# A change to a kernel

A Trainium2 kernel in raw Bass. Each change is traced through the code before it is run; then its result is given, and at the end why.

## The inputs

From the reference program:

~~~python
D_MODEL = 1024
BATCH = 1
SEQ = 1024
DEPTH = 2
N_MIXERS = 2
PLE_DIM = 256
ROPE_THETA = 10000.0
NORM_EPS = 1e-6
Q_BLOCK = 128
MLA_HEADS = 8
MLA_Q_RANK = 256
MLA_KV_RANK = 256
MLA_NOPE_DIM = 128
MLA_ROPE_DIM = 64
MLA_V_DIM = 128
MLA_WIDTH = MLA_HEADS * MLA_V_DIM
MLA_SPLITS = [MLA_Q_RANK, MLA_Q_RANK + MLA_KV_RANK, MLA_Q_RANK + MLA_KV_RANK + MLA_ROPE_DIM]
MLA_IN = MLA_Q_RANK + MLA_KV_RANK + MLA_ROPE_DIM + MLA_WIDTH
DSA_HEADS = 8
DSA_KV_HEADS = 2
DSA_HEAD_DIM = 128
DSA_WIDTH = DSA_HEADS * DSA_HEAD_DIM
IDX_HEADS = 8
IDX_DIM = 64
TOPK_MAX = 256
DSA_SIZES = [DSA_WIDTH, DSA_KV_HEADS * DSA_HEAD_DIM, DSA_KV_HEADS * DSA_HEAD_DIM,
             IDX_HEADS * IDX_DIM, IDX_DIM, IDX_HEADS, DSA_WIDTH]
DSA_SPLITS = [int(v) for v in np.cumsum(DSA_SIZES)[:-1]]
DSA_IN = int(sum(DSA_SIZES))
N_MLA_LAYERS = (DEPTH + 1) // 2
N_DSA_LAYERS = DEPTH // 2
kernel_name = "hybrid_mla_dsa_gated_ple"
_drawn_inputs = setup_inputs
def setup_inputs(seed: int = 0) -> dict:
    key = jax.random.key(seed)
    ks = jax.random.split(key, 20)
    def w(k, shape, fan_in):
        return jax.random.normal(k, shape, jnp.float32) * (fan_in ** -0.5)
    def gain(k, shape):
        return 1.0 + 0.02 * jax.random.normal(k, shape, jnp.float32)
    x = jax.random.normal(ks[0], (BATCH, SEQ, D_MODEL), jnp.float32)
    p = jax.random.normal(ks[1], (DEPTH, BATCH, SEQ, PLE_DIM), jnp.float32)
    offset = jax.random.randint(ks[2], (BATCH, 1), 0, 1024, dtype=jnp.int32)
    positions = jnp.arange(SEQ, dtype=jnp.int32)[None, :] + offset
    return {
        "x": x,
        "p": p,
        "positions": positions,
        "norm_in": gain(ks[3], (DEPTH, D_MODEL)),
        "mla_w_in": w(ks[4], (N_MLA_LAYERS, D_MODEL, MLA_IN), D_MODEL),
        "mla_q_norm": gain(ks[5], (N_MLA_LAYERS, MLA_Q_RANK)),
        "mla_kv_norm": gain(ks[6], (N_MLA_LAYERS, MLA_KV_RANK)),
        "mla_w_uq": w(ks[7], (N_MLA_LAYERS, MLA_Q_RANK, MLA_HEADS * (MLA_NOPE_DIM + MLA_ROPE_DIM)), MLA_Q_RANK),
        "mla_w_uk": w(ks[8], (N_MLA_LAYERS, MLA_KV_RANK, MLA_HEADS, MLA_NOPE_DIM), MLA_KV_RANK),
        "mla_w_uv": w(ks[9], (N_MLA_LAYERS, MLA_KV_RANK, MLA_HEADS, MLA_V_DIM), MLA_KV_RANK),
        "mla_w_out": w(ks[10], (N_MLA_LAYERS, MLA_WIDTH, D_MODEL), MLA_WIDTH),
        "dsa_w_in": w(ks[11], (N_DSA_LAYERS, D_MODEL, DSA_IN), D_MODEL),
        "dsa_w_out": w(ks[12], (N_DSA_LAYERS, DSA_WIDTH, D_MODEL), DSA_WIDTH),
        "ple_w_proj": w(ks[13], (DEPTH, PLE_DIM, D_MODEL), PLE_DIM),
        "ple_norm": gain(ks[14], (DEPTH, D_MODEL)),
        "ple_w_gate": w(ks[15], (DEPTH, D_MODEL, D_MODEL), D_MODEL),
        "final_norm": gain(ks[16], (D_MODEL,)),
    }
def setup_inputs(seed=0):
    import zlib
    import numpy as np
    out = dict(_drawn_inputs(seed))
    spreads = {}
    factors = {'norm_in': 8.0,
     'mla_q_norm': 8.0,
     'mla_kv_norm': 8.0,
     'ple_norm': 78.048,
     'final_norm': 23.399}
    for name, (base, spread) in spreads.items():
        noise = np.random.default_rng([zlib.crc32(name.encode()), seed]).standard_normal(out[name].shape)
        drawn = base * np.exp(spread * noise) if base else spread * noise
        out[name] = __import__('jax').numpy.asarray(drawn.astype(out[name].dtype))
    for name, factor in factors.items():
        out[name] = (out[name] * factor).astype(out[name].dtype)
    return out
~~~

## The kernel

This version passes the check below. Parts that the changes do not touch are left out, as marked.

~~~python
from contextlib import ExitStack
import numpy as np
import concourse.bass as bass
from concourse import mybir
ALU = mybir.AluOpType
ACT = mybir.ActivationFunctionType
F32 = mybir.dt.float32
F32R = mybir.dt.float32r
U32 = mybir.dt.uint32
I32 = mybir.dt.int32
AX_X = mybir.AxisListType.X
P = 128
S = 1024
D = 1024
T = S // P
KD = D // P
CW = 512
HEADS = 8
RANK = 256
NOPE, ROPE_D = 128, 64
# ... lines 21 to 30 left out
PLE = 256
EPS = 1e-6
# ... lines 33 to 38 left out
ACT_TILES = [5, 6, 7]
# ... lines 40 to 47 left out
FIRST_AT = {3: 0, 4: 1, 5: 2, 6: 3, 7: 4}
# ... lines 49 to 66 left out
CHUNKS = [(lay, i) + c for lay in (0, 1) for i, c in enumerate(SEQ[lay])]
# ... lines 68 to 79 left out
def plan():
    steps, now = [], {n: 0 for n in DMA_SEMS + PLAIN_SEMS}
    bank_free = {b: [] for b in range(8)}
# ... lines 83 to 85 left out
    def add(kind, incs=None, ring=None, jobs=0, freed=None, wide=False, **kw):
        s = Step()
        s.kind, s.before = kind, dict(now)
        for n, k in (incs or {}).items():
            now[n] += k * (16 if n in DMA_SEMS else 1)
        s.after = dict(now)
        s.n = dict(kw)
        s.banks, s.free = [], []
        for j in range(jobs):
            if wide:
                first = (ring_at[ring] + 1) // 2 * 2 % 4
                ring_at[ring] = first + 2
                first += 4 if ring == "B" else 0
                banks = [first, first + 1]
            else:
                banks = [ring_at[ring] % 4 + (4 if ring == "B" else 0)]
                ring_at[ring] += 1
            need = {}
            for b in banks:
                for n, v in bank_free[b]:
                    need[n] = max(need.get(n, 0), v)
            s.banks.append(banks[0])
            s.free.append(sorted(need.items()))
            for b in banks:
                bank_free[b] = [(n, s.before[n] + j + 1) for n in freed]
        steps.append(s)
        return s
    def w(chunk, d, shared=False):
        lay, i, name, src, c0, n, buf = chunk
# ... lines 115 to 154 left out
    def split4(src, slot, ready, cols=CW, **kw):
# ... lines 156 to 159 left out
    def next_chunk(lay, i):
        at = [c[:2] for c in CHUNKS].index((lay, i)) + 1
# ... lines 162 to 165 left out
        s.banks, s.free = [wo_banks[t]], [[]]
# ... lines 167 to 170 left out
        bank_free[s.banks[0]] = [("xadd", now["xadd"] + t + 1)]
        wo_banks[t] = s.banks[0]
    def og_early(lay, t, more=False):
# ... lines 174 to 204 left out
    def z_chunk(lay, i, base, prefetch=True, extra=None):
# ... lines 206 to 219 left out
    def rope_job(lay, i, job, slot, extra_inc=None, **kw):
# ... lines 221 to 256 left out
    c_job(4, ring="B", group=None, parts=x_parts[1], tok=second_sums)
# ... lines 258 to 277 left out
        elif k in (4, 5):
# ... lines 279 to 341 left out
    z_chunk(0, 3, CW, prefetch=False, extra=z0_extra)
    att = {"n": 0}
    order = [6, 7, 0, 1, 4, 5, 2, 3]
    def s_step(lay, h, qb, q_ready, first=False, z_done=None, masks=0):
# ... lines 346 to 349 left out
        return dict(lay=lay, ps=n % 3, qb=qb, bank=s.banks[0], nb=s.after["nb"])
    def e_step(args):
        return add("E", {"ex": 1, "pn": 1}, **args).after["pn"]
    def t_step(lay, h, qb, pn, ps):
        jobs = qb // 4 + 1
# ... lines 355 to 436 left out
    def tail(lay, wo0, last_gain, pa_reader):
# ... lines 438 to 446 left out
        def xin(t, j):
            return add("xin", {"xin%d" % (n[0] % 2): 1}, lay=lay, t=t, j=j, slot=n[0] % 2,
                       wait_add=(now["xadd"] - 1) if n[0] >= 2 else None, rows_free=rows_free,
                       x2=now["x2_st"])
        p_at = {}
        def p_load(k):
            if k < 2 * T:
                slot = k % 2
                p_at[k] = add("p_load", {"p_ld%d" % slot: 1}, lay=lay, t=k % T, slot=slot,
                              reader=read_by["pst%d" % slot]).after["p_ld%d" % slot]
        for j in range(2):
            prev = None
            for t in range(T):
# ... lines 460 to 470 left out
                s = proj(lay, wo0 + j, t, ["xadd"], {"xadd": 1}, slot=slot, xin=x.after["xin%d" % slot], j=j, begun=begun,
                         heads=[d for d in range(KD) if begun is None or d not in begun_heads(lay, t)])
                if j == 1:
                    if prev:
                        norm_b(prev[0], 0, prev[1])
                    a = norm_a(t, 0, ("xadd", s.after["xadd"]), g1)
# ... lines 477 to 482 left out
        for j in range(2):
            prev = None
            for t in range(T):
                p_load(n + 1)
                if next_chunk(lay, gj + j):
                    w(next_chunk(lay, gj + j), t)
                    if j == 1:
                        w(next_chunk(1, 0), t)
                pslot = n % 2
                pt = add("p_split", {"hi": 1, "lo": 1}, lay=lay, t=t, slot=pslot, p_ld=p_at[n],
                         pp_done=now["b_full"])
# ... lines 494 to 500 stand in the diff
                    norm_b(last_rows[0], 0, last_rows[1])
                n += 1
                if j == 1 and lay == 0:
                    if prev:
                        norm_b(prev[0], 0, prev[1])
                    add("save_x", {"x2_st": 1}, t=t, ready=q.after["xadd"])
                    a = norm_a(t, 0, ("xadd", q.after["xadd"]), g2)
                    prev = (t, a.after["xn"])
                if j == 0 and t == T - 1 and lay == 1:
                    add("half_final", {"sq": 1, "grown": 1}, ready=q.after["xadd"], gain=g2)
                if j == 1 and lay == 1:
# ... lines 512 to 517 stand in the diff
            add("store_out", {"out_st": 2}, t=T - 1, fin=fin)
        read_by["G"] = ("xn", now["xn"])
        return prev
    cs = add("cs_load", {"cs_ld": 1}, pn=now["b_full"])
    last_rows = tail(0, 4, "in1", ("lo", now["lo"]))
    turn = [0]
    def next_ring():
        turn[0] += 1
        return "BA"[turn[0] % 2]
    def idx_scores(t, heads):
        keys = (t + 1) * P
        for h in heads:
            add("idx", {"b_full": 1, "relu": 1, "sc": 1}, ring=next_ring(), jobs=1, freed=["relu"],
# ... lines 531 to 535 left out
    def qi_job(t, ring="A"):
        rot[t] = rope_job(1, 1, t, t % 2, cs=cs.after["cs_ld"], stack_read=stack_read.get(t - 2), ring=ring,
                          x2=now["x2_st"]).after["rot"]
    def qi_split(t, ring="B"):
        ld = "qi_ld%d" % (t % 2)
        s = add("qi_split", {"b_full": 1, "hi": 1, "lo": 1, ld: 4}, ring=ring, jobs=1, freed=["lo"], slot=t % 2, rot=rot[t])
        stack_read[t] = s.after["hi"]
        qi_ready[t] = s.after[ld]
    def kv_job(t, ring="A"):
        slot = t % 2
        rope_job(1, 2, t, slot, extra_inc={"st%d" % slot: 1, "vcopy": 1}, st_before=now["st%d" % slot], ring=ring)
    def kv_weights(*rows):
        for d in rows:
# ... lines 549 to 579 left out
    def search_begin():
        if bits:
            first = not now["cand"]
            st = add("bit", {"cand": 1 if first else 0, "tally": len(ACT_TILES)}, bit=bits.pop(0), first=first)
# ... lines 584 to 597 left out
    for i in (3, 4):
        for t in range(T):
            ahead(next_chunk(1, i), t)
            slot = t % 2
            st = search_begin()
# ... lines 603 to 650 left out
    z_chunk(1, 6, CW, prefetch=False, extra=z_extra)
# ... lines 652 to 725 left out
    tail(1, 7, "final", ("lo", now["lo"]))
    return steps, now
def build(nc, x, x_t, in_cols, p, positions, norm_in, w_in0, q_norm, kv_norm, w_uq, w_uk, w_uv, w_out0, w_in1, w_out1,
# ... lines 729 to 732 left out
    gains = {"in0": norm_in[0:1, :], "in1": norm_in[1:2, :], "ple0": ple_norm[0:1, :], "ple1": ple_norm[1:2, :],
             "final": final_norm}
    with ExitStack() as ctx:
# ... lines 736 to 738 left out
        ring = [sb("ring_hi", 2 * KD * CW, F32R), sb("ring_lo", 2 * KD * CW, F32R)]
        kpe = [sb("kpe_hi", S, F32R), sb("kpe_lo", S, F32R)]
        head_w = [sb("head_w_hi", 1024, F32R), sb("head_w_lo", 1024, F32R)]
        p_t = [sb("p_t_hi", PLE, F32R), sb("p_t_lo", PLE, F32R)]
        ones_r = sb("ones_r", P, F32R)
        gcol = sb("gcol", KD)
        xr = sb("xr", T * D)
        raw = sb("raw", RAW_SLOTS * CW)
        p0 = sb("p0", 1024)
        p1 = sb("p1", 1024)
# ... lines 749 to 753 left out
        small = sb("small", 128)
        pos_i = sb("pos_i", T, I32)
        frq = sb("frq", NFREQ)
        wis = sb("wis", T * IDX_HEADS)
        bits_u = sb("bits_u", 6 * SPREAD, U32)
        psum = ctx.enter_context(nc.psum_tensor("psum", [P, 8 * CW], F32))
        sem = {n: ctx.enter_context(nc.semaphore(n)) for n in DMA_SEMS + PLAIN_SEMS}
        z_dram = [nc.dram_tensor("z_scratch%d" % l, [D, S], F32, kind="Internal").ap() for l in range(2)]
        x2_dram = nc.dram_tensor("x2_scratch", [S, D], F32, kind="Internal").ap()
        q_dram = nc.dram_tensor("q_scratch", [S, D], F32, kind="Internal").ap()
        kv_dram = nc.dram_tensor("kv_scratch", [S, CW], F32, kind="Internal").ap()
        pe_dram = nc.dram_tensor("pe_scratch", [P, HEADS, S], F32, kind="Internal").ap()
        cs_dram = nc.dram_tensor("cs_scratch", [P, 1024], F32, kind="Internal").ap()
        ms = small[:, 0:8]
        mean = small[:, 8:16]
# ... lines 769 to 774 stand in the diff
        posf = small[:, 40:48]
        nb, sm, ri = small[:, 51:54], small[:, 54:57], small[:, 57:60]
        cnt = small[:, 64:64 + SPREAD]
        need = small[:, 72:72 + SPREAD]
        most = small[:, 88:88 + SPREAD]
        u_bits, u_mask, u_cand, u_inc, u_minus, u_next = (bits_u[:, k * SPREAD:(k + 1) * SPREAD] for k in range(6))
        rows = [p0, p1, cs]
        def stack_at(t):
            return p1[:] if t % 2 == 0 else xr[:, 2 * D:3 * D]
        def turned_at(t):
            return t2[:] if t % 2 == 0 else xr[:, 3 * D:4 * D]
        def bank(b, n=CW):
            return psum[:, b * CW:b * CW + n]
# ... lines 788 to 791 left out
        def landing(g):
            if g in FIRST_AT:
                at = FIRST_AT[g] + 1 if FIRST_AT[g] == 4 else FIRST_AT[g]
                return (cs, gz, t2)[at // 2][:, at % 2 * CW:(at % 2 + 1) * CW]
            return raw[:, g % RAW_SLOTS * CW:(g % RAW_SLOTS + 1) * CW]
        def x_at(d, half):
            return xr[:, d * S + half * CW:d * S + (half + 1) * CW]
        def sq_acc(half):
            return p0[:, half * CW:(half + 1) * CW]
        def sq_slot(half, d):
            k = half * (KD - 1) + d - 1
            return p1[:, k % 2 * CW:(k % 2 + 1) * CW]
        def key_rows(job):
            return xr[:, (4 + job) * D + CW:(5 + job) * D]
        def low_keys(job):
            at = CW + job * 4 * ROPE_D
            return p0[:, at:at + 4 * ROPE_D].rearrange("p (t c) -> p t c", t=4)
        def rs_row(half):
            return xr[:, half * D + CW:(half + 1) * D]
        def w_at(part, buf, d, c0, n):
            if buf == SMALL:
                return head_w[part][:, d * P + c0:d * P + c0 + n]
            at = (buf * KD + d) * CW + c0
            return ring[part][:, at:at + n]
        CT0 = KD * CW
        PT0, V0, Q0, K0, PE0 = 0, 3072, 5120, 6144, 7168
        def pt_at(part, buf, kt, c0, n):
            at = PT0 + buf * 2048 + kt * 256 + c0
            return act[part][:, at:at + n]
        def pt_tiles(part, buf, qb, kt, kts):
            at = PT0 + buf * 2048 + kt * 256
            return act[part][:, at:at + kts * 256].rearrange("p (k c) -> p k c", c=256)[
# ... lines 824 to 826 left out
        def kT1(part, g, c0, n):
            at = (4 + c0 // CW) * S + g * CW + c0 % CW
            return act[part][:, at:at + n]
        def v1(part, g, c0, n):
            at = (6 + c0 // CW) * S + g * CW + c0 % CW
# ... lines 832 to 859 left out
        def side_at(t):
            at = 51 * P if t >= 5 else 59 * P
# ... lines 862 to 896 left out
        def scores_in(b, keys):
            at = b * CW + key_room(keys)
            return psum[:, at:at + keys]
        def keys_of(part, g, c0, n):
            if c0 // CW == (c0 + n - 1) // CW:
                return kT1(part, g, c0, n)
            at, turn = 4 * S + g * CW + c0, S - (CW - P)
# ... lines 904 to 906 left out
        def _(sp):
            for s in steps:
# ... lines 909 to 936 left out
                                         ).then_inc(sem["qi_ld%d" % n["slot"]], 16)
# ... lines 938 to 981 left out
                    sp.wait_ge(sem["b_full"], n["pn"])
                    sp.wait_ge(sem["cs_st"], 16)
                    sp.dma_start(cs[:], cs_dram).then_inc(sem["cs_ld"], 16)
                elif k == "z_last":
                    sp.wait_ge(sem["z_last"], 1)
                    sp.dma_start(z_dram[1][D - P:D, CW:2 * CW], late_gate()[0]).then_inc(sem["z_st1"], 16)
# ... lines 988 to 992 left out
                                 gate_rows(s)).then_inc(sem["z_st%d" % n["slot"]], 16)
                elif k == "proj" and n["name"] in ("q", "kv"):
# ... lines 995 to 1000 left out
                    sp.dma_start(dst, p1[:, n["slot"] * CW:(n["slot"] + 1) * CW]).then_inc(sem["st%d" % n["slot"]], 16)
# ... lines 1002 to 1006 left out
                    sp.dma_start(gz[:], z_dram[n["lay"]][h * P:(h + 1) * P, :]).then_inc(sem["z_ld"], 16)
                elif k == "xin":
                    sp.wait_ge(sem["b_full"], n["rows_free"])
                    if n["wait_add"] is not None:
                        sp.wait_ge(sem["xadd"], n["wait_add"])
# ... lines 1012 to 1016 left out
                                 src[t * P:(t + 1) * P, j * CW:(j + 1) * CW]).then_inc(sem["xin%d" % n["slot"]], 16)
# ... lines 1018 to 1022 left out
                                 ).then_inc(sem["p_ld%d" % n["slot"]], 16)
                elif k == "save_x":
                    sp.wait_ge(sem["xadd"], n["ready"])
                    t = n["t"]
                    sp.dma_start(x2_dram[t * P:(t + 1) * P, :], xr[:, t * D:(t + 1) * D]).then_inc(sem["x2_st"], 16)
# ... lines 1028 to 1042 left out
                elif k == "store_out" and n["t"] == T - 1:
                    t = n["t"]
                    sp.wait_ge(sem["fin_early"], 1)
                    sp.dma_start(out[t * P:(t + 1) * P, 0:CW], xr[:, t * D:t * D + CW]).then_inc(sem["out_st"], 16)
                    sp.wait_ge(sem["fin"], n["fin"])
                    sp.dma_start(out[t * P:(t + 1) * P, CW:D], xr[:, t * D + CW:(t + 1) * D]).then_inc(sem["out_st"], 16)
                elif k == "store_out":
                    sp.wait_ge(sem["fin"], n["fin"])
                    t = n["t"]
                    sp.dma_start(out[t * P:(t + 1) * P, :], xr[:, t * D:(t + 1) * D]).then_inc(sem["out_st"], 16)
            sp.wait_ge(sem["out_st"], total["out_st"])
        @block.gpsimd
        def _(pool):
            chain = [0]
            def linked(ins):
                chain[0] += 1
                ins.then_inc(sem["pool_chain"], 1)
                pool.wait_ge(sem["pool_chain"], chain[0])
            for s in steps:
# ... lines 1062 to 1103 left out
                elif k == "E":
                    row = rows[n["ps"]][:, 0:(n["qb"] + 1) * P]
                    pool.wait_ge(sem["ex"], s.after["ex"])
                    one_over = ri[:, n["ps"]:n["ps"] + 1]
                    linked(nc.gpsimd.tensor_tensor(one_over, sm[:, n["ps"]:n["ps"] + 1], minus_one, ALU.pow))
                    nc.gpsimd.tensor_scalar(row, row, one_over, 1.0, ALU.mult, ALU.mult).then_inc(sem["pn"], 1)
                elif k == "pool_mask":
                    pool.wait_ge(sem["found"], s.before["found"])
                    pool.wait_ge(sem["a_full"], n["a_full"])
                    nc.gpsimd.tensor_scalar(mask_at(n["t"]), score_at(n["t"]), -1.0, -NEG,
                                            ALU.add, ALU.mult).then_inc(sem["mask"], 1)
# ... lines 1115 to 1125 stand in the diff
                    c = 4 * n["half"]
                    pool.wait_ge(sem["tok_ms"], s.after["tok_ms"])
                    linked(nc.gpsimd.tensor_scalar(mean[:, c:c + 4], ms[:, c:c + 4], 1.0 / D, EPS, ALU.mult, ALU.add))
                    for t in range(c, c + 4, 2):
                        last = nc.gpsimd.tensor_tensor(rs[:, t:t + 2], mean[:, t:t + 2], minus_half, ALU.pow)
                    last.then_inc(sem["tok_rs"], 1)
                elif k == "proj" and n["name"] == "c":
                    c = 2 * n["slot"]
                    pool.wait_ge(sem["sq"], s.after["sq"])
                    linked(nc.gpsimd.tensor_scalar(lat_mean[:, c:c + 2], lat_ms[:, c:c + 2], 1.0 / RANK, EPS,
                                                   ALU.mult, ALU.add))
                    linked(nc.gpsimd.tensor_tensor(lat_rs[:, c:c + 2], lat_mean[:, c:c + 2], minus_half, ALU.pow))
                    t = n["job"]
                    nc.gpsimd.tensor_scalar(lat_rs[:, c:c + 2], lat_rs[:, c:c + 2], rs[:, t:t + 1], 1.0,
                                            ALU.mult, ALU.mult).then_inc(sem["rstd"], 1)
        @block.scalar
        def _(act_e):
            def split_hi(s, j, dst, src):
                act_e.wait_ge(sem["b_full"], s.before["b_full"] + j + 1)
                nc.scalar.activation(dst, src, ACT.Copy).then_inc(sem["hi"], 1)
            for s in steps:
                k, n = s.kind, s.n
                if k == "half_final":
# ... lines 1149 to 1158 stand in the diff
                    half = xr[:, t * D:t * D + CW]
                    nc.scalar.activation(half, half, ACT.Copy, scale=rs[:, t:t + 1]).then_inc(sem["fin_early"], 1)
                elif k in ("norm_a", "final"):
                    t = n["t"]
                    act_e.wait_ge(sem[n["ready"][0]] if k == "norm_a" else sem["xadd"],
                                  n["ready"][1] if k == "norm_a" else n["ready"])
                    dst = rows[n["slot"] if k == "norm_a" else 0]
                    nc.scalar.activation(dst[:], xr[:, t * D:(t + 1) * D], ACT.Square,
                                         accum_out=ms[:, t:t + 1]).then_inc(sem["sq"], 1)
# ... lines 1168 to 1173 left out
                elif k == "x_square":
                    d, half = n["d"], n["half"]
                    if d and s.before["xacc"] >= 2:
                        act_e.wait_ge(sem["xacc"], s.before["xacc"] - 1)
                    nc.scalar.activation(sq_slot(half, d) if d else sq_acc(half), x_at(d, half),
                                         ACT.Square).then_inc(sem["xsq"], 1)
                elif k == "dg":
                    act_e.wait_ge(sem["tok_rs"], 2)
                    for t in range(T):
# ... lines 1183 to 1185 left out
                elif k == "rb":
                    for j in range(2):
                        act_e.wait_ge(sem["b_full"], s.before["b_full"] + j + 1)
# ... lines 1189 to 1206 left out
                elif k == "qi_split":
                    ld = "qi_ld%d" % n["slot"]
                    if s.before[ld]:
                        act_e.wait_ge(sem[ld], s.before[ld])
# ... lines 1211 to 1217 left out
                    act_e.wait_ge(sem["b_full"], s.after["b_full"])
                    nc.scalar.activation(low_keys(n["job"]), in4(bank(s.banks[0]))[:, :, ROPE_D:2 * ROPE_D],
                                         ACT.Copy).then_inc(sem["k_low"], 1)
                elif k == "pe_split":
                    stored = "pe_st%d" % (n["t"] % 2)
                    if s.before[stored]:
                        act_e.wait_ge(sem[stored], s.before[stored])
                    act_e.wait_ge(sem["b_full"], s.after["b_full"])
                    nc.scalar.activation(turned_at(n["t"])[:, 0:CW].bitcast(F32R), bank(s.banks[0]), ACT.Copy,
                                         scale=MLA_SCALE).then_inc(sem["hi"], 1)
                elif k == "bit":
                    act_e.wait_ge(sem["cand"], s.after["cand"])
                    act_e.wait_ge(sem["lo"], s.before["lo"])
                    for t in ACT_TILES:
                        i = SEARCH.index(t)
                        if s.before["tally"] or t != ACT_TILES[0]:
                            act_e.wait_ge(sem["tally"], s.before["tally"] + ACT_TILES.index(t))
                        nc.scalar.activation(bank(6, (t + 1) * P), score_at(t), ACT.Sign,
                                             bias=u_cand.bitcast(F32)[:, i:i + 1], scale=-1.0,
                                             accum_out=cnt[:, i:i + 1]).then_inc(sem["tally"], 1)
                elif k == "silu_room":
                    act_e.wait_ge(sem["rot"], n["rot"])
                elif k == "sel":
# ... lines 1241 to 1245 left out
                    nc.scalar.activation(side_at(t), score_at(t), ACT.Sign, bias=u_cand.bitcast(F32)[:, i:i + 1],
                                         scale=-1.0, accum_out=cnt[:, i:i + 1]).then_inc(sem["sgn"], 1)
                elif k == "proj":
                    name, b = n["name"], s.banks[0]
                    if name == "z":
                        slot = n["slot"]
                        if n["lay"] == 0:
                            at = gz[:, slot * CW:(slot + 1) * CW]
                            act_e.wait_ge(sem["zr"], s.after["zr"])
                            nc.scalar.activation(at, at, ACT.Silu).then_inc(sem["zs"], 1)
                        else:
# ... lines 1257 to 1262 left out
                            if s.before["z_st%d" % slot]:
                                act_e.wait_ge(sem["z_st%d" % slot], s.before["z_st%d" % slot])
                            nc.scalar.activation(gate_rows(s), bank(b), ACT.Silu).then_inc(sem["zs"], 1)
                    elif name == "kiwi":
                        act_e.wait_ge(sem["a_full"], s.after["a_full"])
                        act_e.wait_ge(sem["xn"], s.before["xn"])
                        nc.scalar.activation(gz[:, n["slot"] * CW:(n["slot"] + 1) * CW], bank(b),
                                             ACT.Copy).then_inc(sem["fk"], 1)
                    elif name == "c":
# ... lines 1272 to 1275 left out
                        if t in (2, 3):
                            act_e.wait_ge(sem["sq"], 2 * (t - 1))
                        for r in range(2):
                            c = (t if t >= 2 else t + 2) * D + CW + r * RANK
                            nc.scalar.activation(xr[:, c:c + RANK], bank(b)[:, r * RANK:(r + 1) * RANK], ACT.Square,
                                                 scale=rs[:, t:t + 1],
                                                 accum_out=lat_ms[:, 2 * n["slot"] + r:2 * n["slot"] + r + 1]).then_inc(sem["sq"], 1)
                    elif name == "gate":
                        act_e.wait_ge(sem["a_full"], s.after["a_full"])
                        act_e.wait_ge(sem["xadd"], n["wait_add"])
                        nc.scalar.activation(p1[:, n["slot"] * CW:(n["slot"] + 1) * CW], bank(b),
                                             ACT.Sigmoid).then_inc(sem["sg"], 1)
                    elif name == "kv":
                        act_e.wait_ge(sem["a_full"], s.after["a_full"])
                        if n["st_before"]:
                            act_e.wait_ge(sem["st%d" % n["slot"]], n["st_before"])
                        c = n["slot"] * CW + 256
                        nc.scalar.activation(p1[:, c:c + 256], bank(b)[:, 256:512], ACT.Copy).then_inc(sem["vcopy"], 1)
                elif k == "p_split":
                    act_e.wait_ge(sem["p_ld%d" % n["slot"]], n["p_ld"])
                    act_e.wait_ge(sem["b_full"], n["pp_done"])
                    nc.scalar.activation(p_t[0][:], t2[:, n["slot"] * PLE:(n["slot"] + 1) * PLE],
                                         ACT.Copy).then_inc(sem["hi"], 1)
                elif k == "hproj":
                    b, j, name = s.banks[0], n["j"], n["name"]
                    at = {"q": Q0, "k": K0, "v": V0}[name]
                    act_e.wait_ge(sem["b_full"], s.after["b_full"])
# ... lines 1303 to 1307 left out
                    act_e.wait_ge(sem["b_full"], s.after["b_full"])
# ... lines 1309 to 1318 left out
                elif k == "E":
                    ps, keys = n["ps"], (n["qb"] + 1) * P
                    act_e.wait_ge(sem["nb"], n["nb"])
                    nc.scalar.activation(rows[ps][:, 0:keys], rows[ps][:, 0:keys], ACT.Exp, bias=nb[:, ps:ps + 1],
                                         scale=-1.0,
                                         accum_out=sm[:, ps:ps + 1]).then_inc(sem["ex"], 1)
# ... lines 1325 to 1331 left out
                    act_e.wait_ge(sem["b_full"], n["act_free"])
# ... lines 1333 to 1342 left out
        def _(dve):
            chain = [0]
            def linked(ins):
                chain[0] += 1
                ins.then_inc(sem["dve_chain"], 1)
                dve.wait_ge(sem["dve_chain"], chain[0])
            def split_lo(s, j, dst, src, hi):
                dve.wait_ge(sem["hi"], s.before["hi"] + j + 1)
                nc.vector.tensor_tensor(dst, src, hi.bitcast(F32), ALU.subtract).then_inc(sem["lo"], 1)
            def rotate(s, src, groups, half, c_ap, s_ap, dsts):
                pa = p0[:, 0:2 * groups * half].rearrange("p (g u e) -> p g u e", u=2, e=half)
                pb = src
                if s.before["rot"]:
                    dve.wait_ge(sem["rot"], s.before["rot"])
                nc.vector.tensor_tensor(pa, src, c_ap, ALU.mult)
                nc.vector.tensor_tensor(pb, src, s_ap, ALU.mult).then_inc(sem["rot_in"], 1)
# ... lines 1359 to 1371 left out
            for s in steps:
                k, n = s.kind, s.n
                if k == "x_split":
                    d, half = n["d"], n["half"]
                    dve.wait_ge(sem["hi"], s.after["hi"])
                    nc.vector.scalar_tensor_tensor(act_at(1, d, half * CW, CW), x_at(d, half), gcol[:, d:d + 1],
                                                   act_at(0, d, half * CW, CW).bitcast(F32),
                                                   ALU.mult, ALU.subtract).then_inc(sem["lo"], 1)
                elif k == "x_square" and n["d"]:
                    half, d = n["half"], n["d"]
                    dve.wait_ge(sem["xsq"], s.after["xsq"])
                    if s.before["xacc"]:
                        dve.wait_ge(sem["xacc"], s.before["xacc"])
# ... lines 1385 to 1387 left out
                    dve.wait_ge(sem["b_full"], s.after["b_full"])
                    nc.vector.tensor_copy(ms[:, c:c + 4], bank(s.banks[0], 4)).then_inc(sem["tok_ms"], 1)
                elif k == "dg":
                    dve.wait_ge(sem["dg_hi"], 1)
                    for t in range(T):
                        at = slice(t * P, (t + 1) * P)
# ... lines 1394 to 1396 left out
                elif k == "norm_a":
# ... lines 1398 to 1400 left out
                    nc.vector.scalar_tensor_tensor(rows[slot][:], xr[:, t * D:(t + 1) * D], rs[:, t:t + 1], gz[:],
                                                   ALU.mult, ALU.mult).then_inc(sem["xn"], 1)
# ... lines 1403 to 1413 left out
                elif k == "half_final":
                    dve.wait_ge(sem["sq"], s.after["sq"])
                    dve.wait_ge(sem["gain"], n["gain"])
                    half = xr[:, (T - 1) * D:(T - 1) * D + CW]
                    nc.vector.tensor_tensor(half, half, gz[:, 0:CW], ALU.mult).then_inc(sem["grown"], 1)
                elif k == "final":
# ... lines 1420 to 1424 left out
                    nc.vector.scalar_tensor_tensor(rw, rw, rs[:, t:t + 1], gz[:, c:D], ALU.mult, ALU.mult).then_inc(sem["fin"], 1)
# ... lines 1426 to 1432 left out
                elif k == "qi_split":
                    parts = qi_parts(n["slot"])
# ... lines 1435 to 1454 left out
                    dve.wait_ge(sem["b_full"], n["full"])
# ... lines 1456 to 1459 left out
                elif k == "pe_split":
                    both = turned_at(n["t"])
                    dve.wait_ge(sem["hi"], s.after["hi"])
                    nc.vector.scalar_tensor_tensor(both[:, CW:2 * CW].bitcast(F32R), bank(s.banks[0]), MLA_SCALE, both[:, 0:CW],
                                                   ALU.mult, ALU.subtract).then_inc(sem["lo"], 1)
                elif k == "proj":
                    name, b = n["name"], s.banks[0]
                    if name == "z" and n["lay"] == 0:
                        slot = n["slot"]
                        dve.wait_ge(sem["a_full"], s.after["a_full"])
                        if s.before["z_st%d" % slot]:
                            dve.wait_ge(sem["z_st%d" % slot], s.before["z_st%d" % slot])
                        nc.vector.tensor_tensor(gz[:, slot * CW:(slot + 1) * CW], bank(b), rs_row(n["half"]),
                                                ALU.mult).then_inc(sem["zr"], 1)
                    elif name == "kpe":
# ... lines 1475 to 1477 left out
                        nc.vector.tensor_tensor(key_rows(slot), bank(b), rs_row(n["half"]),
                                                ALU.mult).then_inc(sem["fk"], 1)
                    elif name in ("qi", "kv", "q"):
                        dve.wait_ge(sem["a_full"], s.after["a_full"])
                        slot, job = n["slot"], n["job"]
                        st = p1[:, slot * CW:(slot + 1) * CW]
# ... lines 1484 to 1491 left out
                        else:
# ... lines 1493 to 1495 left out
                            if n["st_before"]:
                                dve.wait_ge(sem["st%d" % slot], n["st_before"])
                            rotate(s, bank(b, g * HD).rearrange("p (g u e) -> p g u e", u=2, e=HALF), g, HALF,
                                   trig_tile(cos_all, job, 1, g), trig_tile(sin_all, job, 1, g),
                                   [st[:, 0:g * HD].rearrange("p (g u e) -> p g u e", u=2, e=HALF)])
                    elif name == "c":
                        dve.wait_ge(sem["rstd"], s.after["rstd"])
                        dve.wait_ge(sem["lat_ld"], 32)
                        for r in range(2):
                            c = n["job"] * D + r * RANK
                            last = nc.vector.scalar_tensor_tensor(
                                xr[:, c:c + RANK], bank(b)[:, r * RANK:(r + 1) * RANK],
                                lat_rs[:, 2 * n["slot"] + r:2 * n["slot"] + r + 1], t2[:, r * RANK:(r + 1) * RANK],
                                ALU.mult, ALU.mult)
                        last.then_inc(sem["xn"], 1)
                    elif name == "wo":
                        dve.wait_ge(sem["a_full"], s.after["a_full"])
                        dve.wait_ge(sem["xin%d" % n["slot"]], n["xin"])
                        c = n["job"] * D + n["j"] * CW
                        nc.vector.tensor_tensor(xr[:, c:c + CW], bank(b), p1[:, n["slot"] * CW:(n["slot"] + 1) * CW],
                                                ALU.add).then_inc(sem["xadd"], 1)
                elif k == "key_back":
                    b, job = s.banks[0], n["job"]
                    dve.wait_ge(sem["b_full"], s.after["b_full"])
# ... lines 1520 to 1525 left out
                    else:
                        nc.vector.tensor_scalar(
                            wis[:].rearrange("p (t h) -> p t h", h=IDX_HEADS)[:, 4 * job:4 * job + 4, :],
                            v[:, :, IDX_DIM:IDX_DIM + IDX_HEADS], W_IDX_SCALE, None, ALU.mult).then_inc(sem["widx"], 1)
                    dup = (p1, t2)[n["lay"]][:, job * CW:(job + 1) * CW].rearrange(
                        "p (t r u e) -> p t r u e", t=4, r=2, u=2)
                    rotate(s, v[:, :, 0:64].rearrange("p t (u e) -> p t u e", u=2), 4, 32,
                           trig_tiles(cos_all, 4 * job), trig_tiles(sin_all, 4 * job),
# ... lines 1534 to 1545 stand in the diff
                    b, j, name = s.banks[0], n["j"], n["name"]
                    at = {"q": Q0, "k": K0, "v": V0}[name]
                    if name == "q":
                        dve.wait_ge(sem["hi"], s.after["hi"])
                        nc.vector.scalar_tensor_tensor(region(1, at, j * CW, CW), bank(b), MLA_SCALE,
                                                       region(0, at, j * CW, CW).bitcast(F32),
                                                       ALU.mult, ALU.subtract).then_inc(sem["lo"], 1)
                    else:
                        split_lo(s, 0, region(1, at, j * CW, CW), bank(b), region(0, at, j * CW, CW))
                elif k == "idx":
                    t = n["t"]
                    dst = score_at(t)
                    dve.wait_ge(sem["widx"], s.before["widx"])
                    h, k = n["h"], s.before["sc"]
# ... lines 1560 to 1566 left out
                    if h == 0:
                        nc.vector.tensor_scalar(dst, src, wcol, None, ALU.mult).then_inc(sem["sc"], 1)
                    else:
                        nc.vector.scalar_tensor_tensor(dst, src, wcol, dst, ALU.mult, ALU.add).then_inc(sem["sc"], 1)
# ... lines 1571 to 1574 left out
                elif k == "bit":
# ... lines 1576 to 1583 left out
                    for i, t in enumerate(SEARCH):
                        if t not in ACT_TILES:
                            linked(nc.vector.tensor_scalar(gz[:, 0:(t + 1) * P], score_at(t), cand[:, i:i + 1], 0.0,
                                                           ALU.is_lt, ALU.add, accum_out=cnt[:, i:i + 1]))
# ... lines 1588 to 1628 left out
                elif k == "sel":
# ... lines 1630 to 1633 left out
                    if s.before["found"]:
                        dve.wait_ge(sem["found"], s.before["found"])
# ... lines 1636 to 1642 left out
                elif k == "z_grown":
                    grown = late_gate()[1]
                    dve.wait_ge(sem["zs"], n["ready"])
# ... lines 1646 to 1650 left out
                elif k == "z_last":
                    gate, grown = late_gate()
                    dve.wait_ge(sem["z_grown"], 5)
                    nc.vector.tensor_tensor(gate, gate, grown, ALU.mult).then_inc(sem["z_last"], 1)
                elif k == "mask_first":
                    t = n["t"]
                    dve.wait_ge(sem["found"], s.before["found"])
                    linked(nc.vector.tensor_scalar(mask_first(t), score_at(t), -1.0, -NEG, ALU.add, ALU.mult))
                elif k == "mask":
                    t = n["t"]
                    dve.wait_ge(sem["found"], s.before["found"])
# ... lines 1662 to 1686 left out
                elif k == "T":
                    for j, b in enumerate(s.banks):
                        kts = min(4, n["qb"] + 1 - 4 * j)
                        parts = [pt_tiles(part, n["pbuf"], n["qb"], 4 * j, kts) for part in range(2)]
                        split_lo(s, j, parts[1], in4(bank(b, kts * P)), parts[0])
                elif k == "PV":
                    h, g = n["h"], n["g"]
                    dve.wait_ge(sem["b_full"], s.after["b_full"])
                    dve.wait_ge(sem["z_ld"], n["z_ld"])
                    dst = xr[:].rearrange("p (t c) -> p t c", c=D)[:, 2 * g:2 * g + 2, h * P:(h + 1) * P]
                    nc.vector.tensor_tensor(dst, in4(bank(s.banks[0], 256)), in4(gz[:, g * 256:(g + 1) * 256]),
                                            ALU.mult).then_inc(sem["og"], 1)
                elif k == "og_split":
                    t = n["t"]
                    for i, run in enumerate(OG_RUNS(n["heads"])):
                        a, b = run[0], run[-1] + 1
                        dve.wait_ge(sem["hi"], s.before["hi"] + i + 1)
# ... lines 1704 to 1710 left out
        def _(pe):
            def product(dst, lhs, rhs, start, stop):
                nc.tensor.matmul(dst, lhs(1), rhs(0), start=start, stop=False)
                nc.tensor.matmul(dst, lhs(0), rhs(1), start=False, stop=False)
                return nc.tensor.matmul(dst, lhs(0), rhs(0), start=False, stop=stop)
            def bank_free(s, j=0):
                for name, v in s.free[j]:
                    pe.wait_ge(sem[name], v)
# ... lines 1719 to 1726 left out
                last.then_inc(sem["b_full"], 1)
# ... lines 1728 to 1730 left out
            for s in steps:
# ... lines 1732 to 1739 left out
                        last.then_inc(sem["b_full"], 1)
# ... lines 1741 to 1749 left out
                        last.then_inc(sem["b_full"], 1)
                elif k == "split4":
                    pe.wait_ge(sem[n["ready"][0]], n["ready"][1])
# ... lines 1753 to 1760 left out
                    last.then_inc(sem["b_full"], 1)
# ... lines 1762 to 1767 left out
                    last.then_inc(sem["b_full"], 1)
# ... lines 1769 to 1774 left out
                    last.then_inc(sem["b_full"], 1)
# ... lines 1776 to 1784 left out
                    last.then_inc(sem["b_full"], 1)
# ... lines 1786 to 1791 left out
                    last.then_inc(sem["b_full"], 1)
                elif k == "wo_head":
                    pe.wait_ge(sem["lo"], n["ready"])
# ... lines 1795 to 1799 left out
                elif k == "proj":
                    name, b, buf = n["name"], s.banks[0], n["buf"]
                    if name == "c" and n["group"]:
                        if n["job"]:
                            continue
                        for d in range(KD):
                            pe.wait_ge(sem["lo"], n["parts"][d])
# ... lines 1807 to 1809 left out
                            for one_of in n["group"]:
                                if d == 0:
                                    bank_free(one_of)
                                t = one_of.n["job"]
                                last = product(bank(one_of.banks[0]), lambda part: act_at(part, d, t * P, P),
# ... lines 1815 to 1818 left out
                    bank_free(s)
                    if not n["parts"]:
                        pe.wait_ge(sem["lo"], n["act"])
                    if n["half"] is not None:
                        half, m = n["half"], n["job"] % 4 if name == "z" else 0
                        for d in range(KD):
# ... lines 1825 to 1830 left out
                            last = product(bank(b), lambda part: w_at(part, buf, d, m * P, P),
                                           lambda part: act_at(part, d, half * CW, CW), d == 0, d == KD - 1)
                    elif name == "wo":
                        t = n["job"]
                        for d in n["heads"]:
                            pe.wait_ge(sem[n["w_ready"][d][0]], n["w_ready"][d][1])
                            last = product(bank(b), lambda part: act_at(part, d, t * P, P),
                                           lambda part: w_at(part, buf, d, 0, CW),
                                           n["begun"] is None and d == n["heads"][0], d == n["heads"][-1])
                    else:
                        t = n["job"]
                        for d in range(KD):
                            pe.wait_ge(sem[n["w_ready"][d][0]], n["w_ready"][d][1])
                            if n["parts"]:
                                pe.wait_ge(sem["lo"], n["parts"][d])
                                if d == KD - 2:
                                    token_sums(n["tok"])
                            last = product(bank(b), lambda part: act_at(part, d, t * P, P),
                                           lambda part: w_at(part, buf, d, 0, CW), d == 0, d == KD - 1)
                    last.then_inc(sem["a_full"], 1)
                elif k == "pp":
                    pe.wait_ge(sem["lo"], n["ready"])
# ... lines 1853 to 1862 stand in the diff
                    pe.wait_ge(sem["lo"], n["c_ready"])
                    bank_free(s)
                    if name in ("q", "k"):
                        off, step, lat = {"q": (0, 128, 0), "k": (512, 128, 2)}[name]
                        for r in range(2):
                            last = product(bank(b), lambda part: head_w[part][:, off + r * step:off + r * step + P],
                                           lambda part: ring[part][:, CT0 + (lat + r) * S + j * CW:CT0 + (lat + r) * S + (j + 1) * CW],
                                           r == 0, r == 1)
                    else:
                        for i in range(2):
                            kt = 2 * j + i
                            for r in range(2):
                                last = product(bank(b)[:, i * 256:(i + 1) * 256],
                                               lambda part: ring[part][:, CT0 + (2 + r) * S + kt * P:CT0 + (2 + r) * S + (kt + 1) * P],
                                               lambda part: p_t[part][:] if r == 0 else head_w[part][:, 768:1024],
                                               r == 0, r == 1)
                    last.then_inc(sem["b_full"], 1)
                elif k == "idx":
# ... lines 1881 to 1883 left out
                    bank_free(s)
# ... lines 1885 to 1889 left out
                    last.then_inc(sem["b_full"], 1)
                elif k == "S":
                    lay, qb = n["lay"], n["qb"]
                    pe.wait_ge(sem["lo"], n["q_ready"])
                    bank_free(s)
                    keys = (qb + 1) * P
                    for c0, cn in key_spans(keys):
                        dst = scores_in(s.banks[0], keys)[:, c0:c0 + cn]
                        if lay == 0:
                            product(dst, lambda part: region(part, Q0, qb * P, P),
# ... lines 1900 to 1920 left out
                        last.then_inc(sem["b_full"], 1)
                elif k == "PV":
                    g, lay = n["g"], n["lay"]
                    pe.wait_ge(sem["lo"], n["ready"])
# ... lines 1925 to 1932 left out
                    last.then_inc(sem["b_full"], 1)
# ... lines 1934 to 1955 left out
~~~

## The check

Each version is built for the chip and then run in the instruction-level simulator with its race detector on. The run must end, and the outputs must be finite and agree with the reference within bounds. A version can fail by a data race, a semaphore race, a deadlock, NaN or inf, wrong values, a read of memory that it has not written, or a refusal by the build. The simulator fills memory that was never written with NaN and refuses most reads of bytes that still belong to an earlier tile.

## Change 1, to the kernel above

~~~diff
--- before.py
+++ after.py
@@ -494,7 +494,8 @@
                 read_by["pst%d" % pslot] = ("lo", pt.after["lo"])
                 s = proj(lay, gj + j, t, ["sg"], {"sg": 1}, slot=n % 2, j=j,
                          wait_add=now["xadd"] - 1)
-                q = add("pp", {"b_full": 1, "pp": 1, "xadd": 1}, ring="B", jobs=1, freed=["pp"],
+                parts = 2 if lay == 1 and j == 1 and t == T - 1 else 1
+                q = add("pp", {"b_full": parts, "pp": parts, "xadd": parts}, ring="B", jobs=parts, freed=["pp"], parts=parts,
                         t=t, j=j, slot=n % 2, ready=pt.after["lo"], w_ready=ppw[j], sg=s.after["sg"])
                 read_by["headW" if j == 0 else "kpe"] = ("b_full", q.after["b_full"])
                 if n == 0:
@@ -512,6 +513,8 @@
                     if t:
                         add("store_out", {"out_st": 1}, t=t - 1, fin=fin)
                     early = {"fin_early": 1} if t == T - 1 else {}
+                    if t == T - 1:
+                        add("quarter_final", {"sq": 1}, ready=q.after["xadd"] - 1)
                     fin = add("final", dict(early, sq=1, rstd=1, fin=1), t=t, ready=q.after["xadd"],
                               gain=g2).after["fin"]
         if lay == 1:
@@ -769,6 +772,7 @@
         rs = small[:, 16:24]
         lat_ms, lat_mean, lat_rs = small[:, 96:104], small[:, 104:112], small[:, 112:120]
         half_ms, half_mean = small[:, 96:97], small[:, 97:98]
+        quarter_ms, quarter_mean = small[:, 98:99], small[:, 99:100]
         one = small[:, 120:121]
         minus_half = small[:, 36:38]
         minus_one = small[:, 38:39]
@@ -1115,11 +1119,14 @@
                 elif k == "half_final":
                     pool.wait_ge(sem["sq"], s.after["sq"])
                     linked(nc.gpsimd.tensor_scalar(half_mean, half_ms, 1.0 / D, EPS, ALU.mult, ALU.add))
+                elif k == "quarter_final":
+                    pool.wait_ge(sem["sq"], s.after["sq"])
+                    linked(nc.gpsimd.tensor_scalar(quarter_mean, quarter_ms, 1.0 / D, half_mean, ALU.mult, ALU.add))
                 elif k in ("norm_a", "final"):
                     t = n["t"]
                     pool.wait_ge(sem["sq"], s.after["sq"])
                     linked(nc.gpsimd.tensor_scalar(mean[:, t:t + 1], ms[:, t:t + 1], 1.0 / D,
-                                                   half_mean if k == "final" and t == T - 1 else EPS, ALU.mult, ALU.add))
+                                                   quarter_mean if k == "final" and t == T - 1 else EPS, ALU.mult, ALU.add))
                     nc.gpsimd.tensor_tensor(rs[:, t:t + 1], mean[:, t:t + 1], minus_half[:, 0:1],
                                             ALU.pow).then_inc(sem["rstd"], 1)
                 elif k == "tok":
@@ -1149,10 +1156,15 @@
                     act_e.wait_ge(sem["xadd"], n["ready"])
                     at = (T - 1) * D
                     nc.scalar.activation(rows[0][:, 0:CW], xr[:, at:at + CW], ACT.Square, accum_out=half_ms).then_inc(sem["sq"], 1)
+                elif k == "quarter_final":
+                    act_e.wait_ge(sem["xadd"], n["ready"])
+                    at = (T - 1) * D + CW
+                    nc.scalar.activation(rows[0][:, CW:CW + 256], xr[:, at:at + 256], ACT.Square,
+                                         accum_out=quarter_ms).then_inc(sem["sq"], 1)
                 elif k == "final" and n["t"] == T - 1:
                     t = n["t"]
                     act_e.wait_ge(sem["xadd"], n["ready"])
-                    nc.scalar.activation(rows[0][:, CW:D], xr[:, t * D + CW:(t + 1) * D], ACT.Square,
+                    nc.scalar.activation(rows[0][:, CW + 256:D], xr[:, t * D + CW + 256:(t + 1) * D], ACT.Square,
                                          accum_out=ms[:, t:t + 1]).then_inc(sem["sq"], 1)
                     act_e.wait_ge(sem["rstd"], s.after["rstd"])
                     act_e.wait_ge(sem["grown"], 1)
@@ -1534,12 +1546,14 @@
                            [dup[:, :, r] for r in range(2)])
                 elif k == "pp":
                     dve.wait_ge(sem["sg"], n["sg"])
-                    dve.wait_ge(sem["b_full"], s.after["b_full"])
-                    st = p1[:, n["slot"] * CW:(n["slot"] + 1) * CW]
-                    nc.vector.tensor_tensor(st, bank(s.banks[0]), st, ALU.mult).then_inc(sem["pp"], 1)
-                    dve.wait_ge(sem["pp"], s.after["pp"])
-                    c = n["t"] * D + n["j"] * CW
-                    nc.vector.tensor_tensor(xr[:, c:c + CW], xr[:, c:c + CW], st, ALU.add).then_inc(sem["xadd"], 1)
+                    w = CW // n["parts"]
+                    for i in range(n["parts"]):
+                        dve.wait_ge(sem["b_full"], s.before["b_full"] + i + 1)
+                        st = p1[:, n["slot"] * CW + i * w:n["slot"] * CW + (i + 1) * w]
+                        nc.vector.tensor_tensor(st, bank(s.banks[i], w), st, ALU.mult).then_inc(sem["pp"], 1)
+                        dve.wait_ge(sem["pp"], s.before["pp"] + i + 1)
+                        c = n["t"] * D + n["j"] * CW + i * w
+                        nc.vector.tensor_tensor(xr[:, c:c + w], xr[:, c:c + w], st, ALU.add).then_inc(sem["xadd"], 1)
                 elif k == "p_split":
                     split_lo(s, 0, p_t[1][:], t2[:, n["slot"] * PLE:(n["slot"] + 1) * PLE], p_t[0][:])
                 elif k == "hproj":
@@ -1853,10 +1867,13 @@
                     pe.wait_ge(sem["w"], n["w_ready"])
                     bank_free(s)
                     wp = head_w if n["j"] == 0 else kpe
-                    for r in range(2):
-                        last = product(bank(s.banks[0]), lambda part: p_t[part][:, r * P:(r + 1) * P],
-                                       lambda part: wp[part][:, r * CW:(r + 1) * CW], r == 0, r == 1)
-                    last.then_inc(sem["b_full"], 1)
+                    w = CW // n["parts"]
+                    for i in range(n["parts"]):
+                        bank_free(s, i)
+                        for r in range(2):
+                            last = product(bank(s.banks[i], w), lambda part: p_t[part][:, r * P:(r + 1) * P],
+                                           lambda part: wp[part][:, r * CW + i * w:r * CW + (i + 1) * w], r == 0, r == 1)
+                        last.then_inc(sem["b_full"], 1)
                 elif k == "hproj":
                     b, j, name = s.banks[0], n["j"], n["name"]
                     pe.wait_ge(sem["w"], n["w_ready"])
~~~

### Trace

1. The hunks, in order.
- Plan, `pp`: `parts = 2` only for lay 1, j 1, t 7. `b_full`, `pp` and `xadd` rise by `parts`; `jobs=parts` banks come from ring B (banks 4 to 7).
- Plan, tail: a step `quarter_final` (`sq` +1, `ready = q.after["xadd"] - 1`) is added before the last `final`.
- Names: `quarter_ms = small[:, 98:99]`, `quarter_mean = small[:, 99:100]`.
- GpSimd: `quarter_mean` is computed from `quarter_ms` and `half_mean`; the last `final` adds `quarter_mean` instead of `half_mean`.
- ScalarE: a new Square over 256 columns of `xr` into `rows[0][:, 512:768]`; the last Square shrinks to 768:1024.
- VectorE `pp`: a loop over parts of width `w`.
- TensorE `pp`: a loop over parts with `bank_free(s, i)` and one `b_full` increment each.

2. Plan counts. Call the values before the split step B (`b_full`), Q (`pp`), X (`xadd`). After it they are B+2, Q+2, X+2. In `add`, job 0 takes bank `ring_at % 4 + 4` and job 1 the next bank of the ring, so the two banks differ. `bank_free[b] = (pp, before + j + 1)` gives Q+1 for the first bank and Q+2 for the second, matching the two VectorE multiplies that read them. `read_by["kpe"]` takes `q.after["b_full"]` = B+2, the end of both parts. `final` has `ready` = X+2 and `quarter_final` has X+1.

3. The steps with parts = 1 (first trip, middle trip, all of lay 0). Here `w = 512`, `i = 0`, `s.before["b_full"] + 1` equals the old `s.after["b_full"]`, and `s.before["pp"] + 1` equals the old `s.after["pp"]`. `bank(s.banks[0], 512)` is the old `bank(s.banks[0])`. TensorE waits twice on `s.free[0]`, the second time on a value already reached. These trips keep their operands and values.

4. Name shadowing. `w = CW // n["parts"]` is assigned inside the VectorE and TensorE block functions, and `i` becomes a loop variable there. The function `w(chunk, d)` lives in `plan()`, another scope. The printed lines of both blocks use `w_at`, `wp` and `sem["w"]`, never a bare `w`; several branches are left out. The lambdas are called inside `product` during the same trip, so `r`, `i` and `w` hold their current values.

5. TensorE, split step. `wp = kpe`, width S = 1024. With w = 256 the moving slices are i=0: r=0 0:256, r=1 512:768; i=1: r=0 256:512, r=1 768:1024. All lie within 1024, and each is the matching column half of the old `r*CW:(r+1)*CW`. Each part opens with `start = (r == 0)` on its first matmul, in its own bank. The Trainium skill, "PSUM — Partial Sum Buffer", states that a first matmul clears the written-bits of only the bank that holds its output, so part 1 does not disturb part 0. The output `[128, 256]` fp32 is half a bank. The increment sits on `last`, a matmul, and the same page states that matmuls complete in program order, so B+1 means part 0 is whole and B+2 means part 1 is whole.

6. PSUM conflict. Can TensorE write part 1 while VectorE reads part 0? It can, but these are different banks by step 2. Can part 1's bank still have a reader? `bank_free(s, 1)` waits for the values recorded when that bank was last taken. In the tail, ring B's last users are earlier `pp` steps, freed by `pp` counts; whether `norm_b` or `proj` take ring B is in lines left out, and any such step goes through the same `add` bookkeeping. Deadlock? With four banks, the second bank's previous user precedes this step, and its VectorE multiply needs nothing from this step.

7. VectorE, split step. The slot is `n % 2`; let o = slot·512. After `wait_ge(sem["sg"], n["sg"])`, which covers the Sigmoid writing `p1[:, o:o+512]`:
- i=0: wait `b_full` ≥ B+1; multiply `p1[o:o+256]` by the first bank, `pp` → Q+1; wait Q+1; add into `xr[7680:7936]` (c = 7·1024 + 512), `xadd` → X+1.
- i=1: wait B+2; multiply `p1[o+256:o+512]`, `pp` → Q+2; wait Q+2; add into `xr[7936:8192]`, `xadd` → X+2.
Each read-after-write on `st` has its `pp` wait. The add of i=0 and the multiply of i=1 have only the `b_full` wait between them, which does not cover the add, and they touch disjoint bytes. Each multiply has one PSUM input, and all operands start at partition 0.

8. Semaphore race on `xadd` at X+1. ScalarE waits for X+1 while two increments follow X. Both come from VectorE, and the `pp` wait at Q+2 stands between them. The Trainium skill, "PSUM — Partial Sum Buffer", calls the VectorE queue strict FIFO. The gate Sigmoid already uses `wait_add=now["xadd"] - 1`, a value that later increments pass over, and that wait is computed before the `pp` step, so its number is unchanged. Increment X+1 belongs to the add of columns 7680:7936, which `at = (T-1)*D + CW` = 7680 with 256 columns reads exactly.

9. ScalarE writes to `rows[0]` (p0). The new Square writes p0[512:768]. The previous writer is `final` of t=6, whose Square writes all of `rows[0]` on the same engine and raises `sq`. Is this write-after-write ordered? Between them on ScalarE stand `p_split` and the gate Sigmoid of t=7, with no direct `sq` wait. A chain exists: VectorE's `final` of t=6 reads `rs[:, 6]`, which GpSimd writes after `wait_ge(sem["sq"], s.after["sq"])`; VectorE's wait on `rstd` is in lines 1420 to 1424, left out. That instruction precedes the `pp` step of t=7 on VectorE, whose add raises X+1, and ScalarE waits for X+1. The last Square writes p0[768:1024], disjoint from the new one, after waiting for X+2.

10. The new scalars. Columns 98 and 99 alias `lat_ms` slot 1 (c = 2: columns 98:100), used by the `c` projection of layer 0 and read there under the `sq` wait, long before the tail of layer 1. `quarter_ms` is written by `accum_out` before GpSimd's wait `sq ≥ s.after["sq"]` passes. `quarter_mean` is written by a `linked` instruction, so the following `final` reads it after `pool_chain`. `half_mean` was written by a `linked` instruction at `half_final`. The form, an immediate first scalar with a `[128,1]` fp32 SBUF pointer as the second, is the form printed for `mean`; no PSUM operand reaches GpSimd.

11. `sq` counts. With value V before, `quarter_final` raises V+1 and `final` V+2, both on ScalarE in that order. GpSimd waits V+1, then V+2. The plan adds one for each.

12. Values. half_mean = ss(0:512)/D + EPS. quarter_mean = ss(512:768)/D + half_mean. mean = ss(768:1024)/D + quarter_mean = ss(0:1024)/D + EPS, with EPS counted once.

13. In-place overwrite. VectorE's `final` of t=7 scales `rw` in `xr`, which the new Square reads. `rs[:, 7]` is produced after GpSimd's waits for V+1 and V+2, so through `rstd` both Squares are complete first.

14. Weighing. Counts, banks, slices and sums agree in steps 2 to 13, and no fault is certain on the printed lines. The riskiest new access is ScalarE's read of `xr[7680:7936]` while VectorE still works on the second half; `act_e.wait_ge(sem["xadd"], n["ready"])` at X+1 closes it. A residual risk is the p0 write of step 9, whose chain passes through unprinted lines. The version is expected to pass.

Verdict before the run: it passes the check (chance of passing: 88 in 100).

### Result

The version passed the check.

## Why change 1 passed

A near version failed with a data race:

~~~text
PsumBankConflict: PSUM bank conflict (core 0): DVE READ(psum) and the earlier PE WRITE(psum) both use PSUM bank 6, partitions 0-31, and nothing orders them: the earlier instruction is PE instruction #6816 and engine DVE is only synchronized with PE instructions through #6810.
Prior Instruction I-17000 :  PE Matmult out=[dt.float32@psum_set+3328:[[4096, 128], [1, 256]]] in=[dt.float32r@kpe_hi_set+768:[[1024, 128], [1, 256]], dt.float32r@p_t_hi_set+128:[[256, 128], [1, 128]]] start_tensor_calc=False stop_tensor_calc=True tile_size=(128, 128) tile_position=(0, 0)  update:S[b_full]++1
[cut]
~~~

From that version to this one:

~~~diff
--- before.py
+++ after.py
@@ -496,5 +496,5 @@
                          wait_add=now["xadd"] - 1)
                 parts = 2 if lay == 1 and j == 1 and t == T - 1 else 1
-                q = add("pp", {"b_full": parts, "pp": parts, "xadd": parts}, ring="B", jobs=1, freed=["pp"], parts=parts,
+                q = add("pp", {"b_full": parts, "pp": parts, "xadd": parts}, ring="B", jobs=parts, freed=["pp"], parts=parts,
                         t=t, j=j, slot=n % 2, ready=pt.after["lo"], w_ready=ppw[j], sg=s.after["sg"])
                 read_by["headW" if j == 0 else "kpe"] = ("b_full", q.after["b_full"])
@@ -1551,5 +1551,5 @@
                         dve.wait_ge(sem["b_full"], s.before["b_full"] + i + 1)
                         st = p1[:, n["slot"] * CW + i * w:n["slot"] * CW + (i + 1) * w]
-                        nc.vector.tensor_tensor(st, bank(s.banks[0])[:, i * w:(i + 1) * w], st, ALU.mult).then_inc(sem["pp"], 1)
+                        nc.vector.tensor_tensor(st, bank(s.banks[i], w), st, ALU.mult).then_inc(sem["pp"], 1)
                         dve.wait_ge(sem["pp"], s.before["pp"] + i + 1)
                         c = n["t"] * D + n["j"] * CW + i * w
@@ -1870,6 +1870,7 @@
                     w = CW // n["parts"]
                     for i in range(n["parts"]):
+                        bank_free(s, i)
                         for r in range(2):
-                            last = product(bank(s.banks[0])[:, i * w:(i + 1) * w], lambda part: p_t[part][:, r * P:(r + 1) * P],
+                            last = product(bank(s.banks[i], w), lambda part: p_t[part][:, r * P:(r + 1) * P],
                                            lambda part: wp[part][:, r * CW + i * w:r * CW + (i + 1) * w], r == 0, r == 1)
                         last.then_inc(sem["b_full"], 1)
~~~

The split `pp` step lets TensorE compute its second 256-column part while VectorE reads the first, because `dve.wait_ge(sem["b_full"], s.before["b_full"] + i + 1)` covers only the parts up to i. This is safe because `jobs=parts` takes two banks of ring B, both engines address `bank(s.banks[i], w)`, and `bank_free(s, i)` makes TensorE wait for the second bank's earlier reader.

The near version kept `jobs=1` and placed both parts in `bank(s.banks[0])[:, i * w:(i + 1) * w]`. Its message names a DVE read and a PE write in bank 6. The write lands at `psum_set+3328` = 6·512 + 256, the upper half of that bank, with `kpe_hi_set+768` = 512 + 256 (r = 1, i = 1): the last matmul of part 1. DVE was synchronized only through #6810, six instructions before #6816, and one part is 2 × 3 = 6 matmuls. The read is therefore likely the multiply of part 0, columns 0:256.

The deciding rule is in the message and in the Trainium skill, "PSUM — Partial Sum Buffer": two engines on one bank and quadrant at once collide even on disjoint columns, with wrong data and an error status on the chip. In the unsplit kernel the wait on `s.after["b_full"]` covered the whole bank's matmuls before any read. A chip run of either version: not run.

The trace in hindsight. Step 6 decided it, with step 2: TensorE's part 1 overlaps VectorE's read of part 0, but in a different bank. Steps 9 and 13 rested on VectorE's `rstd` wait in left-out lines, step 6 on unprinted users of ring B, and step 4 on unprinted branches that could use a bare `w` or `i`. The pass settles these for the simulator's run: no race on `rows[0]`, on `xr` or on the second bank, and no semaphore race at X+1. Step 14 named ScalarE's read of `xr[7680:7936]` as riskiest; the near version's fault lay in the PSUM overlap of step 6.

To carry over. When one matmul step is split into parts that each release a reader, and TensorE writes the next part without waiting for that reader, check that every part has its own PSUM bank or quadrant and that a wait covers the earlier reader there; unordered accesses to disjoint columns of one bank and quadrant still collide.
